# A change to a kernel

A Trainium2 kernel in raw Bass. Each change is traced through the code before it is run; then its result is given, and at the end why.

## The inputs

From the reference program:

~~~python
D_MODEL = 1024
BATCH = 1
SEQ = 256
DEPTH = 2
CHUNK = 64
N_MEM = 256
NORM_EPS = 1e-6
NEG_BIG = -1e30
GATE_CLIP = 60.0
MIX_WIDTH = D_MODEL
POOL_WIDTH = MIX_WIDTH // 2
POOL_WINDOWS = (2, 4, 8, 16)
POOL_GROUPS = len(POOL_WINDOWS)
POOL_GROUP_DIM = POOL_WIDTH // POOL_GROUPS
REC_WIDTH = MIX_WIDTH - POOL_WIDTH
REC_EXPAND = 128
REC_HEADS = REC_WIDTH // REC_EXPAND
REC_HEAD_DIM = REC_WIDTH // REC_HEADS
ATT_HEADS = 16
ATT_HEAD_DIM = MIX_WIDTH // ATT_HEADS
BAND_CHUNKS = 8
BAND = (BAND_CHUNKS + 1) * CHUNK
REL_CLIP = 256
MEM_HEADS = 4
MEM_HEAD_DIM = D_MODEL // MEM_HEADS
FF_DIM = 4 * D_MODEL
N_EVEN = (DEPTH + 1) // 2
N_ODD = DEPTH // 2
N_A_LAYERS = DEPTH // 2
N_B_LAYERS = DEPTH - N_A_LAYERS
HEAD_DIM = 64
SB_HEADS = D_MODEL // HEAD_DIM
SWA_Q_HEADS = D_MODEL // HEAD_DIM
SWA_KV_HEADS = 4
SWA_GROUP = SWA_Q_HEADS // SWA_KV_HEADS
WINDOW = 128
Q_BLOCK = 128
D_FF = 2816
ROPE_THETA = 10000.0
RMS_EPS = 1e-6
FFN_RES_SCALE = 0.5
def setup_inputs(seed=0):
    out = dict(first_inputs(seed))
    for name, value in second_inputs(seed + 1).items():
        if name != "x":
            out[name + "_2"] = value
    return out
def setup_inputs(seed=0):
    import zlib
    import numpy as np
    out = dict(_drawn_inputs(seed))
    spreads = {}
    factors = {'rec_out_gain': 2.774,
     'rel_bias': 4.163,
     'ffn1_norm_2': 8.0,
     'mix_norm_2': 8.0,
     'ffn2_norm_2': 8.0,
     'kv_norm_2': 8.0,
     'swa_sinks_2': 200.0,
     'final_norm_2': 23.749}
    for name, (base, spread) in spreads.items():
        noise = np.random.default_rng([zlib.crc32(name.encode()), seed]).standard_normal(out[name].shape)
        drawn = base * np.exp(spread * noise) if base else spread * noise
        out[name] = __import__('jax').numpy.asarray(drawn.astype(out[name].dtype))
    for name, factor in factors.items():
        out[name] = (out[name] * factor).astype(out[name].dtype)
    return out
~~~

## The kernel

This version passes the check below. Parts that the changes do not touch are left out, as marked.

~~~python
from contextlib import ExitStack
import numpy as np
import concourse.bass as bass
from concourse import mybir
P = 128
S = 256
TB = S // P
D = 1024
KT = D // P
CH = 256
RAW = 3
RING = 3
AHEAD = RING - 1
# ... lines 14 to 16 left out
REL = 256
FF = 4096
DFF = 2816
LEVELS = (64, 32, 16, 8, 4, 2, 1)
POOL_WINDOWS = (2, 4, 8, 16)
GATE_CLIP = 60.0
# ... lines 23 to 28 stand in the diff
CONTEXTS_BEHIND = {5: (0,), 6: (1,), 8: (2,), 9: (3,), 11: (4,), 12: (5,), 13: (6, 7)}
class Counts:
    def __init__(self, norm, rms, xn, turned, x, y, chunk, copied, hid, hid_hi, up, head, ctx, rot):
        self.norm, self.rms, self.xn, self.turned, self.x, self.y = norm, rms, xn, turned, x, y
        self.chunk, self.copied = chunk, copied
        self.hid, self.hid_hi, self.up, self.head, self.ctx, self.rot = hid, hid_hi, up, head, ctx, rot
def constants():
# ... lines 36 to 41 left out
    for m in LEVELS:
        half = (i // m) % 2
        mid = (i // (2 * m)) * 2 * m + m - 1
        tau, tok = i[:, None], i[None, :]
        right = (half[None, :] == 1) & (tau > mid[None, :]) & (tau <= tok)
        left = (half[None, :] == 0) & (tau > tok) & (tau <= mid[None, :])
        span.append(right | left)
        same = (i[:, None] // (2 * m)) == (i[None, :] // (2 * m))
# ... lines 50 to 70 left out
    half = 32
# ... lines 72 to 87 left out
def build(nc, a, out):
# ... lines 89 to 96 left out
    def sb(name, shape, dt=f32):
        return ctx.enter_context(nc.sbuf_tensor(name, shape, dt))
    def sem(name):
        return ctx.enter_context(nc.semaphore(name))
    with ctx:
        raw = sb("raw", [P, RAW, 2048])
        w_hi = sb("w_hi", [P, RING, 2048], f32r)
        w_lo = sb("w_lo", [P, RING, 2048], f32r)
        x = sb("x", [P, TB, D])
        xn = sb("xn", [P, TB, D])
        at_h = sb("at_h", [P, KT, S], f32r)
        at_l = sb("at_l", [P, KT, S], f32r)
# ... lines 109 to 112 left out
        gain = sb("gain", [P, 2, D])
        ident = sb("ident", [P, P])
        zeros = sb("zeros", [P, 512], bf16)
        stat = sb("stat", [P, 8, 2 * N_NORMS])
# ... lines 117 to 120 left out
        Y = ctx.enter_context(nc.psum_tensor("Y", [P, 4, 512], f32))
        C = ctx.enter_context(nc.psum_tensor("C", [P, 4, 512], f32))
# ... lines 123 to 128 left out
        def tiles(ap, n):
            return ap.rearrange("p (a b) -> p a b", a=n)
# ... lines 131 to 135 left out
        scores = room(3 * 4 * P)
        score = [tiles(scores[:, i * 4 * P:(i + 1) * 4 * P], 4) for i in range(3)]
# ... lines 138 to 145 left out
        h_stat = tiles(room(8 * 8), 8)
        pool_w = tiles(room(4 * P), 4)
        flat = "p a b -> p (a b)"
        pool_c = [both[0].rearrange(flat), fall[0]]
        pooled = both[1]
        mem_x = tiles(arena[:, 4 * TB * 512:4 * TB * 512 + TB * D], TB)
# ... lines 152 to 157 stand in the diff
        SEEN = 3 * P
        front = room(2 * SEEN + 4 * S)
        pr_all = room(3 * 2 * SEEN)
        pT_all = room(3 * 2 * S)
        bias = [front[:, 2 * SEEN + i * 2 * S:2 * SEEN + (i + 1) * 2 * S] for i in range(2)]
        sc = [front[:, i * SEEN:(i + 1) * SEEN] for i in range(2)]
# ... lines 164 to 181 left out
        loaded = [sem(f"loaded{i}") for i in range(RAW)]
        hi_split = sem("hi_split")
        lo_split = sem("lo_split")
        chunk_done = sem("chunk_done")
        cols_copied = sem("cols_copied")
        up_used = sem("up_used")
        y_ready = sem("y_ready")
        squared = sem("squared")
        guessed = sem("guessed")
        x_ready = sem("x_ready")
        xn_ready = sem("xn_ready")
# ... lines 193 to 199 stand in the diff
        act_seq = sem("act_seq")
        dve_seq = sem("dve_seq")
        tokens_in = [sem(f"tokens_in{b}") for b in range(TB)]
        mem_in, ident_in = sem("mem_in"), sem("ident_in")
        setup = sem("setup")
# ... lines 205 to 232 left out
        turned, rotated = sem("turned"), sem("rotated")
# ... lines 234 to 246 left out
        def col(name, l, c, off=0):
            first = c * CH + off
            return weight(name, l).rearrange("(k p) n -> p k n", p=P)[:, :, bass.ds(first, CH)]
        def row(name, l, r, off=0):
            return weight(name, l)[bass.ds(r * CH + off, CH), :].rearrange("(k p) n -> p k n", p=P)
        even_cols = [("w_in_ab", 0, c, "T" if c in (2, 3) else "N", "at") for c in (8, 9, 4, 5, 0, 1, 2, 3, 6, 7)]
# ... lines 253 to 276 left out
        gain_rows = [ng[0, 0], a["mem_norm_gain"], *(ng[0, i] for i in range(1, 6)), *(ng[1, i] for i in range(6)),
# ... lines 278 to 331 left out
        before, so_far = [], dict(norm=0, rms=0, xn=0, turned=0, x=0, y=0, chunk=0, copied=0, hid=0,
                                  hid_hi=0, up=0, head=0, ctx=0, rot=0)
# ... lines 334 to 341 left out
        for s, at in before:
# ... lines 343 to 354 left out
        def score_bank(h):
            return C[:, h % 2, :] if h // 2 % 2 == 0 else Y[:, 2 + h % 2, :]
        hid_pairs = [t.rearrange("p a (b c) -> p (a b) c", c=S) for t in (hid_h, hid_l)]
        def att_pair(k, i):
            return hid_pairs[k][:, i, :] if i < 6 else (at_h, at_l)[k][:, i, :]
        def part_bank(i):
            return Y[:, i % 2, :]
        def att_bank(p):
            return Y[:, 2 + p % 2, 0:S] if p < 5 else C[:, (p - 5) % 2, 0:S]
        def ctx_bank(kind, i):
            if kind == "mem":
                return Y[:, i, :] if i < 2 else C[:, i - 2, :]
            return Y[:, i % 2, 0:S] if i < 6 else C[:, i - 6, 0:S]
        block = ctx.enter_context(nc.Block())
        @block.sync
        def _(sp):
            def load(src, slot, at, first=False):
                if not first:
# ... lines 373 to 386 stand in the diff
                    for r in range(4):
                        load(row(s[1], s[2], r), (n + r) % RAW, n + r)
                elif s[0] == "att":
                    for i, (name, l, c, _, _) in enumerate(s[2]):
                        load(col(name, l, c), (n + i) % RAW, n + i)
                    for r in range(4):
                        load(row(s[3], 0, r), (n + 12 + r) % RAW, n + 12 + r)
                elif s[0] == "relu_ff":
                    l, end = s[1], n + 2 * N_REL - 1
                    load(col("w_ff1", l, 0), n % RAW, n)
                    with nc.sync.Fori(0, (N_REL - 1) // 3) as t:
                        for j in range(3):
                            up, down = n + 1 + 2 * j, n + 2 + 2 * j
                            load(col("w_ff1", l, j + 1, t * (3 * CH)), up % RAW, t * 6 + up)
                            load(row("w_ff2", l, j, t * (3 * CH)), down % RAW, t * 6 + down)
                    load(row("w_ff2", l, N_REL - 1), end % RAW, end)
                elif s[0] == "swiglu":
                    wi, wo, l, end = s[1] + "_w_in_2", s[1] + "_w_out_2", s[2], n + 3 * N_GLU - 1
                    load(col(wi, l, 0), n % RAW, n)
                    load(col(wi, l, N_GLU), (n + 1) % RAW, n + 1)
                    with nc.sync.Fori(0, (N_GLU - 1) // 2) as t:
                        for j in range(2):
                            gate = n + 2 + 3 * j
                            load(col(wi, l, j + 1, t * (2 * CH)), gate % RAW, t * 6 + gate)
                            load(col(wi, l, N_GLU + j + 1, t * (2 * CH)), (gate + 1) % RAW, t * 6 + (gate + 1))
                            load(row(wo, l, j, t * (2 * CH)), (gate + 2) % RAW, t * 6 + (gate + 2))
                    load(row(wo, l, N_GLU - 1), end % RAW, end)
                elif s == ("norm", "out"):
                    for b in range(TB):
                        sp.wait_ge(xn_ready, at.xn + b + 1)
                        sp.dma_start(out[0, b * P:(b + 1) * P, :], xn[:, b, :]).then_inc(out_done, 16)
            sp.wait_ge(out_done, 16 * TB)
        @block.gpsimd
        def _(pool):
# ... lines 421 to 426 stand in the diff
                for b, (first, end) in enumerate(SEEN_BLOCKS):
                    p = pair_pr[k % 3][:, :, first:end]
                    share = a_stat[:, 2, 4 * k + b:4 * k + 4:2][:, :, None].broadcast_to([P, 2, end - first])
# ... lines 430 to 435 stand in the diff
                            pool.wait_ge(*gain_done[i - 2])
                        pool.dma_start(gain[:, i % 2, :], gain_rows[i].partition_broadcast(P)).then_inc(gains_in[i % 2], 16)
                if s[0] == "even_cols":
                    pool.dma_start(lb, a["rec_lb_logits"][0].partition_broadcast(P)).then_inc(lb_in, 16)
                    pool.wait_ge(chunk_done, at.chunk + 2)
                    for i in range(2):
                        pool.dma_start(pool_c[i], a["pool"][:, i * 4 * S:(i + 1) * 4 * S]).then_inc(pool_in, 16)
                    pool.wait_ge(chunk_done, at.chunk + 4)
                    for to, src in ((og, a["rec_out_gain"][0].partition_broadcast(P)),
# ... lines 445 to 447 left out
                        pool.dma_start(to, src).then_inc(even_in, 16)
                elif s[0] == "kv_cols":
                    pool.wait_ge(x_ready, at.x)
                    for to, src in ((rope[:, 0, :], a["cos"]), (rope[:, 1, :], a["sin"]), (turn_c, a["turn"]),
                                    (low_c, a["low"]), (high_c, a["high"]), (mask, a["swa"]),
                                    (sinks[:, 0:16], a["swa_sinks_2"][0].partition_broadcast(P))):
                        pool.dma_start(to, src).then_inc(swa_in, 16)
# ... lines 455 to 457 left out
                elif s[0] == "att" and s[1] == "band":
# ... lines 459 to 462 left out
                    def load_bias(p):
# ... lines 464 to 467 left out
                        for q, keys in ((0, S), (64, 192)):
                            src = bass.AP(table.tensor, first + q, [[1, 64], [2 * REL + 1, 2], [1, keys]])
                            pool.dma_start(to[q:q + 64, :, 0:keys], src).then_inc(bias_in[p % 2], 16)
# ... lines 471 to 476 left out
                elif s[0] == "att":
                    pool.wait_ge(x_ready, at.x)
                    for to, src in ((mask[:, 0:P], a["strict"]), (suffix_c, a["suffix"]), (minus_c, a["minus"])):
                        pool.dma_start(to, src).then_inc(stick_in, 16)
                    pool.wait_ge(stick_in, 48)
                    nc.gpsimd.tensor_scalar(unseen_b[:], mask[:, 0:P], -1.0, -NEG, ALU.add, ALU.mult).then_inc(unseen_ready, 1)
                    nc.gpsimd.tensor_copy(ident_b[:], ident[:]).then_inc(unseen_ready, 1)
                    strict = mask[:, None, 0:P].broadcast_to([P, 2, P])
                    for h in range(2 * PAIRS):
                        pool.wait_ge(keep_ready, h + 1)
                        own = tiles(pair_pr[h // 2 % 3][:, h % 2, :], 3)[:, 0:3:2, :]
                        nc.gpsimd.tensor_tensor(own, own, strict, ALU.mult).then_inc(keep_masked, 1)
        @block.scalar
        def _(act):
# ... lines 491 to 497 left out
            def hi(n, t=None):
                if n >= N_CHUNKS:
                    return
                step = (lambda k, v: v) if t is None else (lambda k, v: t * k + v)
                act.wait_ge(loaded[n % RAW], step(6 // RAW * 16, 16 * (n // RAW + 1)))
# ... lines 503 to 508 stand in the diff
                act.wait_ge(squared, j + 1)
                ln = nc.scalar.activation(stat[:, 1, j:j + 1], stat[:, 0, j:j + 1], ACT.Ln, bias=eps[:, 1:2], scale=4.0 / D)
                nc.scalar.activation(stat[:, 3, j:j + 1], stat[:, 0, j:j + 1], ACT.Identity, bias=eps[:, 2:3], scale=-4.0 / D)
                again(ln)
                nc.scalar.activation(stat[:, 2, j:j + 1], stat[:, 1, j:j + 1], ACT.Exp, scale=-0.5).then_inc(guessed, 1)
            def norm_guess(to, at, behind_rows=False):
                for b in range(TB):
                    if behind_rows and b == 1:
                        hi(at.chunk - 1 + AHEAD)
                    if to == "mem":
                        act.wait_ge(mem_in, 16)
                    elif at.x == 0:
                        act.wait_ge(tokens_in[b], 16)
# ... lines 522 to 529 stand in the diff
                                             tiles(banks[:, 2 * b + h, :], 4), ACT.Copy).then_inc(at_hi, 1)
            def norm(to, at, double, behind_rows):
                if to != "same":
                    norm_guess(to, at, behind_rows)
                if double:
                    act.wait_ge(kdup_ready, 1)
                    nc.scalar.activation(kdup, C[:, 2:4, :].rearrange("p a (b c) -> p (a b) c", b=2), ACT.Copy) \
                        .then_inc(kdup_copied, 1)
# ... lines 538 to 548 stand in the diff
                        act.wait_ge(y_ready, at.y)
                    else:
                        if behind_rows:
                            hi(at.chunk - 1 + AHEAD)
                        act.wait_ge(chunk_done, at.chunk)
                    guess(Y[:, 2 * b:2 * b + 2, :], b, at)
            def copied(i, specs, to, at):
                act.wait_ge(chunk_done, at.chunk + i + 1)
                f = ACT.Silu if specs is even_cols and i < 2 else ACT.Copy
                nc.scalar.activation(to[i], tiles(C[:, i % 4, :], 2), f).then_inc(cols_copied, 1)
            def part_copied(i, kind, at):
                act.wait_ge(chunk_done, at.chunk + i + 1)
                to, src, size = qkv_to[i], tiles(part_bank(i), 2), 64 ** -0.5 if PARTS[i][0] == "q" else 1.0
                if kind == "band" and PARTS[i][0] == "q":
                    to, src = backwards(to.rearrange(flat)), tiles(part_bank(i), 4)
                nc.scalar.activation(to, src, ACT.Copy, scale=size).then_inc(cols_copied, 1)
            def meanwhile(specs, to, at, behind_rows):
                then = behind_post(at)
                post(at, behind_rows)
                n = len(specs)
                for i in range(n):
                    hi(at.chunk + i + AHEAD)
                    if n > 2 and i == n - 1:
                        norm_hi("at", then, Y)
                    copied(i, specs, to, at)
                    if i == 0:
                        norm_guess("at", then)
                if n == 2:
                    norm_hi("at", then, Y)
            def cols(specs, to, at):
# ... lines 579 to 584 left out
            def relu_ff(at):
                n = at.chunk
                def units(j, t=None):
                    step = (lambda v: v) if t is None else (lambda v: t * 3 + v)
                    up = n if j == 0 else n + 2 * j - 1
                    act.wait_ge(chunk_done, up + 1 if t is None else t * 6 + (up + 1))
                    nc.scalar.activation(relu[j % 3], C[:, j % 3, :], ACT.Relu).then_inc(cols_copied, 1)
                    act.wait_ge(cols_copied, step(at.copied + j + 1))
# ... lines 593 to 602 left out
            def swiglu(at):
                n = at.chunk
                def gate(j, t=None):
                    step = (lambda k, v: v) if t is None else (lambda k, v: t * k + v)
                    act.wait_ge(chunk_done, step(6, (n if j == 0 else n + 3 * j - 1) + 1))
                    nc.scalar.activation(relu[j % 2], C[:, 2 * (j % 2), :], ACT.Silu).then_inc(cols_copied, 1)
# ... lines 609 to 624 left out
            def contexts(i, at, kind):
# ... lines 626 to 629 left out
                if kind == "mem":
                    nc.scalar.activation(at_h[:, 2 * i:2 * i + 2, :], tiles(ctx_bank(kind, i), 2), ACT.Copy).then_inc(ctx_hi, 1)
                elif kind == "band":
                    nc.scalar.activation(tiles(att_pair(0, i), 2), backwards(att_bank(i)), ACT.Copy).then_inc(ctx_hi, 1)
                elif kind == "stick":
                    nc.scalar.activation(att_pair(0, i), att_bank(i), ACT.Copy).then_inc(ctx_hi, 1)
                else:
                    nc.scalar.activation(at_h[:, i, :], ctx_bank(kind, i), ACT.Copy).then_inc(ctx_hi, 1)
            def softmax(heads, at):
                h0 = at.head
                for i in range(heads + 4):
# ... lines 641 to 649 left out
                    if 2 <= i < heads + 2:
# ... lines 651 to 654 left out
                        nc.scalar.activation(pT[k % 2], C[:, 2 + k % 2, :], ACT.Copy).then_inc(probs_copied, 1)
# ... lines 656 to 704 left out
            def even_cols_(specs, to, at):
                f = f_t.rearrange(flat)
                for i in range(len(specs)):
# ... lines 708 to 729 left out
                    elif i == 8:
                        act.wait_ge(lb_scaled, 1)
                        nc.scalar.activation(xn[:, 0, :], xn[:, 0, :], ACT.Ln, bias=1.0).then_inc(gates_ln, 1)
# ... lines 733 to 736 left out
            def even(at):
# ... lines 738 to 742 left out
                for l in range(1 + len(LEVELS)):
# ... lines 744 to 746 left out
                    bank = 2 * (l % 2)
                    nc.scalar.activation(tiles(fall[l % 2], 2), Y[:, bank:bank + 2, :], ACT.Exp).then_inc(level_exp, 1)
# ... lines 749 to 756 left out
                for b in range(TB):
                    act.wait_ge(rec_turned, b + 1)
                    nc.scalar.activation(at_h[:, 4:8, b * P:(b + 1) * P], tiles(C[:, b, :], 4), ACT.Copy).then_inc(rec_hi, 1)
# ... lines 760 to 790 left out
        def _(dve):
# ... lines 792 to 794 left out
                seq[0] += 1
                ins.then_inc(dve_seq, 1)
                dve.wait_ge(dve_seq, seq[0])
            def lo(n, t=None):
                if n >= N_CHUNKS:
                    return
# ... lines 801 to 806 stand in the diff
                again(V.tensor_scalar(scratch[1], scratch[0], -0.5, 1.5, ALU.mult, ALU.add))
                again(V.tensor_tensor(scratch[2], guess, scratch[1], ALU.mult))
            def rms(b, at):
                j = 2 * at.rms + b
                guess, v4, part, r = (stat[:, k, j:j + 1] for k in (2, 3, 4, 6))
                dve.wait_ge(guessed, j + 1)
                again(V.scalar_tensor_tensor(part, guess, v4, guess, ALU.mult, ALU.mult))
                again(V.scalar_tensor_tensor(r, part, 3.0, guess, ALU.add, ALU.mult))
            def scaled(src, b, at, same=False):
                j = 2 * at.rms + b
                if same:
                    j -= 2
# ... lines 819 to 835 stand in the diff
                        V.tensor_tensor(l[part], tiles(banks[:, 2 * b + k, :], 4), h[part].bitcast(f32),
                                        ALU.subtract).then_inc(at_lo, 1)
            def norm(to, at):
                norm_scale(to, at)
# ... lines 840 to 851 stand in the diff
            def post(at, behind_lo=False):
                for b in range(TB):
                    if behind_lo and b == 1:
                        lo(at.chunk - 1 + AHEAD)
                    again(scaled(Y[:, 2 * b:2 * b + 2, :].rearrange(flat), b, at))
                    V.tensor_tensor(x[:, b, :], x[:, b, :], xn[:, b, :], ALU.add).then_inc(x_ready, 1)
            def meanwhile(n, at):
                then = behind_post(at)
                post(at, True)
                for i in range(n):
                    lo(at.chunk + i + AHEAD)
                    if i == 0:
                        norm_scale("at", then)
                    if i == n - 1:
                        norm_lo("at", then, Y)
            def add(factor, at):
                for b in range(TB):
                    if b == 0:
                        dve.wait_ge(y_ready, at.y)
                    else:
                        dve.wait_ge(chunk_done, at.chunk)
                    V.scalar_tensor_tensor(x[:, b, :], Y[:, 2 * b:2 * b + 2, :].rearrange(flat), factor, x[:, b, :],
                                           ALU.mult, ALU.add).then_inc(x_ready, 1)
# ... lines 875 to 877 left out
            def relu_ff(at):
                n = at.chunk
                def units(j, t=None):
                    dve.wait_ge(hid_hi, at.hid_hi + j + 1 if t is None else t * 3 + (at.hid_hi + j + 1))
                    V.tensor_tensor(hid_l[:, j % 3, :], full[j % 3], hid_h[:, j % 3, :].bitcast(f32),
                                    ALU.subtract).then_inc(hid_lo, 1)
# ... lines 884 to 890 left out
            def swiglu(at):
                n = at.chunk
                def units(j, t=None):
                    step = (lambda k, v: v) if t is None else (lambda k, v: t * k + v)
                    dve.wait_ge(chunk_done, step(6, (n if j == 0 else n + 3 * j - 1) + 2))
                    dve.wait_ge(cols_copied, step(2, at.copied + j + 1))
                    up = C[:, 2 * (j % 2) + 1, :]
                    V.tensor_tensor(full[j % 2], up, relu[j % 2], ALU.mult)
                    V.tensor_tensor(hid_h[:, j % 2, :], up, relu[j % 2], ALU.mult).then_inc(up_used, 1)
                    dve.wait_ge(up_used, step(2, at.up + j + 1))
                    V.tensor_tensor(hid_l[:, j % 2, :], full[j % 2], hid_h[:, j % 2, :].bitcast(f32),
                                    ALU.subtract).then_inc(hid_lo, 1)
# ... lines 903 to 917 left out
            def contexts(i, at, kind):
                dve.wait_ge(ctx_hi, at.ctx + i + 1)
                if kind == "mem":
                    V.tensor_tensor(at_l[:, 2 * i:2 * i + 2, :], tiles(ctx_bank(kind, i), 2),
                                    at_h[:, 2 * i:2 * i + 2, :].bitcast(f32), ALU.subtract).then_inc(ctx_lo, 1)
                elif kind == "band":
                    V.tensor_tensor(tiles(att_pair(1, i), 2), backwards(att_bank(i)), tiles(att_pair(0, i).bitcast(f32), 2),
                                    ALU.subtract).then_inc(ctx_lo, 1)
                elif kind == "stick":
                    V.tensor_tensor(att_pair(1, i), att_bank(i), att_pair(0, i).bitcast(f32), ALU.subtract).then_inc(ctx_lo, 1)
                else:
                    V.tensor_tensor(at_l[:, i, :], ctx_bank(kind, i), at_h[:, i, :].bitcast(f32),
                                    ALU.subtract).then_inc(ctx_lo, 1)
            def softmax(heads, at):
                h0 = at.head
                for i in range(heads + 5):
                    if i < heads:
# ... lines 935 to 940 left out
                        V.tensor_scalar(a_stat[:, 0, two], a_stat[:, 4, two], -0.0625, None, ALU.mult).then_inc(scores_max, 1)
# ... lines 942 to 952 left out
            def maxima(kind, p, at, bank):
# ... lines 954 to 977 left out
                else:
                    V.tensor_scalar(a_stat[:, 0, four], a_stat[:, 4, four], -1.0, None, ALU.mult).then_inc(scores_max, 2)
# ... lines 980 to 1033 left out
            def rope_(t, c, done):
                cos, sin = (rope[:, i:i + 1, :].broadcast_to([P, 2, S]) for i in range(2))
                dve.wait_ge(turned, done + c + 1)
# ... lines 1037 to 1041 left out
            def rope_keys(at):
                dve.wait_ge(swa_in, 16 * 7)
                V.tensor_scalar(sinks[:, 16:32], sinks[:, 0:16], -1.0, None, ALU.mult).then_inc(sink_ready, 1)
                rope_(kT, 0, at.rot - 1)
# ... lines 1046 to 1052 left out
            def even_cols_(n, at):
                f = f_t.rearrange(flat)
                by_block = lambda t: t[:, None, :].broadcast_to([P, TB, 512])
                for i in range(n):
                    lo(at.chunk + i + AHEAD)
                    if i == 0:
                        dve.wait_ge(lb_in, 16)
                        V.tensor_tensor(lb, lb, lb, ALU.subtract).then_inc(lb_shifted, 1)
# ... lines 1061 to 1065 left out
                    elif i == 3:
                        dve.wait_ge(cols_copied, at.copied + 4)
# ... lines 1068 to 1074 left out
                    elif i == 5:
                        dve.wait_ge(even_in, 16 * 7)
                        by_head = g_t.rearrange("p b (h d) -> p (b h) d", h=4)
                        V.tensor_tensor(by_head, by_head, og[:, None, :].broadcast_to([P, 8, P]), ALU.mult).then_inc(gated, 1)
                    elif i == 6:
                        dve.wait_ge(gates_exp, 1)
                        again(V.scalar_tensor_tensor(soft_f, f, 0.0, soft_f, ALU.min, ALU.subtract))
                        V.tensor_tensor(key, soft_f, f, ALU.subtract).then_inc(keys_shared, 1)
                    elif i == 7:
                        V.tensor_tensor(tiles(xn[:, 0, :], 2), tiles(exp_f, 2), by_block(lb), ALU.mult).then_inc(lb_scaled, 1)
                        dve.wait_ge(keys_exp, 1)
                        V.tensor_tensor(tiles(key, 2), tiles(key, 2), by_block(not_lb), ALU.mult).then_inc(keys_ready, 1)
                    elif i == 8:
                        dve.wait_ge(gates_ln, 1)
                        dve.wait_ge(keys_shared, 1)
                        V.tensor_tensor(f, soft_f, xn[:, 0, :], ALU.add).then_inc(decays_ready, 1)
            def even(at):
# ... lines 1092 to 1101 left out
                for l in range(2 + len(LEVELS)):
                    if l < 1 + len(LEVELS):
# ... lines 1104 to 1110 left out
                        V.tensor_tensor(by_half(both[l % 2], 1), by_half(q_d, 1), by_half(decay, 1), ALU.mult).then_inc(level_both, 1)
                    if l >= 1:
                        dve.wait_ge(level_score, l + 1)
                        bank = 2 * (l % 2)
                        if l == 1:
                            V.tensor_copy(score[2], tiles(C[:, bank, :], 4)).then_inc(level_used, 1)
# ... lines 1117 to 1129 left out
                for b in range(TB):
                    r = h_stat[:, 6, 4 * b:4 * b + 4][:, :, None].broadcast_to([P, 4, P])
                    again(V.tensor_tensor(tiles(xn[:, b, 0:512], 4), tiles(C[:, 2 + b, :], 4), r, ALU.mult))
                    V.tensor_tensor(xn[:, b, 0:512], xn[:, b, 0:512], g_t[:, b, :], ALU.mult).then_inc(rec_normed, 1)
                lo(at.chunk + AHEAD)
                for b in range(TB):
                    dve.wait_ge(rec_hi, b + 1)
                    part = (slice(None), slice(4, 8), slice(b * P, (b + 1) * P))
                    V.tensor_tensor(at_l[part], tiles(C[:, b, :], 4), at_h[part].bitcast(f32), ALU.subtract).then_inc(rec_lo, 1)
# ... lines 1139 to 1169 left out
        def _(pe):
            mm = nc.tensor.matmul
            def split_ready(n, t=None):
                pe.wait_ge(lo_split, n + 1 if t is None else t * 6 + (n + 1))
            def col_chunk(n, kind, h, l, bank, t=None, split=None):
                split_ready(n, t)
                if split is not None:
                    pe.wait_ge(at_lo, split + 1)
                wh, wl = (w[:, n % RING, :].rearrange("p (k c) -> p k c", k=KT) for w in (w_hi, w_lo))
                for i in range(2):
                    part = slice(i * P, (i + 1) * P)
                    to = bank[:, i * S:(i + 1) * S]
                    if kind == "T":
                        passes = [((wh[:, k, part], h[:, k, :]), (wh[:, k, part], l[:, k, :]), (wl[:, k, part], h[:, k, :]))
                                  for k in range(KT)]
                    else:
                        passes = [((h[:, k, part], wh[:, k, :]), (h[:, k, part], wl[:, k, :]), (l[:, k, part], wh[:, k, :]))
                                  for k in range(KT)]
                    order = [(k, j) for k in range(KT) for j in range(3)]
                    if split is not None:
                        order = [(k, j) for j in ((0, 2, 1) if kind == "T" else (0, 1, 2)) for k in range(KT)]
                    for step, (k, j) in enumerate(order):
                        if split is not None and step % 4 == 0 and (kind == "N" or i == 0) and step // KT != 1:
# ... lines 1193 to 1198 stand in the diff
                for b in blocks:
                    for k in range(2):
                        part = slice(b * P, (b + 1) * P)
                        for still, moving, j in ((h[k], wh, 0), (h[k], wl, 1), (l[k], wh, 2)):
                            for half in range(2):
                                last = mm(Y[:, 2 * b + half, :], still[:, part], moving[:, k, half * 512:(half + 1) * 512],
                                          start=first and k == 0 and j == 0, stop=end and k == 1 and j == 2)
                    if b == 1:
                        last.then_inc(chunk_done, 1)
                    elif end:
                        last.then_inc(y_ready, 1)
            def cols(specs, at, some=None):
                for i in range(len(specs)) if some is None else some:
                    kind, src = specs[i][3:]
# ... lines 1213 to 1218 stand in the diff
                pe.wait_ge(cols_copied, at.copied)
                cols(specs, at, range(n))
                norm(behind_post(at), Y)
                cols(specs, at, range(n, len(specs)))
            def rows(at, some, of=None):
                def chunk(r, blocks=range(TB)):
                    row_chunk(at.chunk + r, [at_h[:, 2 * r + k, :] for k in range(2)], [at_l[:, 2 * r + k, :] for k in range(2)],
                              r == 0, r == 3, blocks=blocks)
                for r in some:
                    if of is not None:
# ... lines 1229 to 1235 left out
            def norm(at, banks, doubled=False, warm=False):
                for b in range(TB):
# ... lines 1238 to 1241 left out
                    pe.wait_ge(xn_ready, at.xn + b + 1)
# ... lines 1243 to 1258 left out
            def relu_ff(at, same):
# ... lines 1260 to 1262 left out
                def down(j, t=None, end=False):
                    pe.wait_ge(hid_lo, at.hid + j + 1 if t is None else t * 3 + (at.hid + j + 1))
                    row_chunk(n + 2 * N_REL - 1 if end else n + 2 * j + 2, *hidden(j % 3), False, end, t)
                if same:
                    pe.wait_ge(cols_copied, at.copied)
# ... lines 1268 to 1275 left out
            def swiglu(at, same):
# ... lines 1277 to 1280 left out
                def down(j, t=None, end=False):
                    pe.wait_ge(hid_lo, at.hid + j + 1 if t is None else t * 2 + (at.hid + j + 1))
# ... lines 1283 to 1294 left out
            def softmax(heads, at):
                h0 = at.head
                pe.wait_ge(cols_copied, at.copied)
# ... lines 1298 to 1324 left out
            def scores(kind, p, at, bank):
# ... lines 1326 to 1348 left out
            def pairs(at):
                h0 = at.head
                pe.wait_ge(cols_copied, at.copied)
# ... lines 1352 to 1388 left out
            def att(kind, specs, at):
# ... lines 1390 to 1396 left out
                for j in range(14):
                    if j < 12:
                        if j >= 2:
                            pe.wait_ge(cols_copied, c0 + j - 1)
                        col_chunk(n + j, specs[j][3], at_h, at_l, part_bank(j), split=at.turned - 4 if j == 0 else None)
                    else:
                        if j == 12:
                            pe.wait_ge(cols_copied, c0 + 12)
                            pe.wait_ge(ctx_lo, at.ctx + 5)
                        att_rows(j - 12)
                    for p in CONTEXTS_BEHIND.get(j, ()):
                        pe.wait_ge(cols_copied, c0 + PARTS.index(f"v{p // 2}") + 1)
# ... lines 1409 to 1414 left out
                    if j in SCORES_BEHIND:
                        p = SCORES_BEHIND[j]
                        pe.wait_ge(cols_copied, c0 + PARTS.index(f"k{p // 2}") + 1)
# ... lines 1418 to 1431 left out
            def rope_(t, c, at):
                mm(Y[:, c, :], turn_c, halves(t, c), start=True, stop=True).then_inc(turned, 1)
            def rope_keys(at):
                pe.wait_ge(cols_copied, at.copied + 2)
                pe.wait_ge(swa_in, 16 * 7)
                rope_(kT, 0, at)
            def q_cols_(specs, at):
                n = len(specs)
                for i in range(n + 1):
                    if i < n:
                        cols(specs, at, [i])
                    if i >= 1:
                        pe.wait_ge(cols_copied, at.copied + i)
                        rope_(qT, i - 1, at)
            def double(at):
                pe.wait_ge(rotated, at.rot)
                for h in range(4):
                    last = mm(C[:, 2 + h // 2, h % 2 * S:(h % 2 + 1) * S], low_c if h % 2 == 0 else high_c, kT[:, h // 2, :],
                              start=True, stop=True)
                last.then_inc(kdup_ready, 1)
            def even_cols_(specs, at):
                for i in range(len(specs)):
                    cols(specs, at, [i])
                    if i == 3:
                        norm(at, Y)
                    elif i == 6:
                        pe.wait_ge(at_lo, at.turned + 4)
                        pe.wait_ge(pool_in, 32)
                        pe.wait_ge(cols_copied, at.copied + 6)
                        for g in range(4):
                            for b in range(TB):
                                table = pool_c[g // 2][:, (g % 2 * 2 + b) * S:(g % 2 * 2 + b + 1) * S]
                                last = mm(Y[:, 2 + g // 2, g % 2 * S:(g % 2 + 1) * S], u_t[:, b, g * P:(g + 1) * P], table,
                                          start=b == 0, stop=b == 1)
                        last.then_inc(pool_ready, 1)
                    elif i == 8:
                        pe.wait_ge(keys_ready, 1)
                        for b in range(TB):
                            for h in range(4):
                                last = nc.tensor.transpose(Y[:, b, h * P:(h + 1) * P], tiles(key, 8)[:, 4 * b + h, :], ident[:])
# ... lines 1472 to 1478 left out
            def even(at):
                pe.wait_ge(decays_ready, 1)
                pe.wait_ge(keys_copied, 1)
                for l in range(2 + len(LEVELS)):
# ... lines 1483 to 1494 left out
                    if l == 0:
                        pe.wait_ge(cols_copied, at.copied)
                        for b in range(TB):
                            part = slice(b * P, (b + 1) * P)
# ... lines 1499 to 1501 left out
                    if l >= 1:
# ... lines 1503 to 1505 left out
                        bank = 2 * (l % 2)
# ... lines 1507 to 1514 left out
                for b in range(TB):
                    for h in range(4):
                        head = slice(h * P, (h + 1) * P)
                        if b == 1:
                            mm(C[:, 2 + b, head], score[2][:, h, :], v_t[:, 0, head], start=True, stop=False)
                        last = mm(C[:, 2 + b, head], score[b][:, h, :], v_t[:, b, head], start=b == 0, stop=True)
                last.then_inc(rec_ready, 1)
                rows(at, range(2))
                for b in range(TB):
                    pe.wait_ge(rec_normed, b + 1)
                    for h in range(4):
                        last = nc.tensor.transpose(C[:, b, h * P:(h + 1) * P], xn[:, b, h * P:(h + 1) * P], ident[:])
                    last.then_inc(rec_turned, 1)
                pe.wait_ge(rec_lo, TB)
            pe.wait_ge(ident_in, 16)
            pe.wait_ge(setup, 1)
# ... lines 1531 to 1536 stand in the diff
                    elif last[0] == "add":
                        stay_warm(WARM_ADD)
                    if after[0] in ("relu_ff", "swiglu") and s[1] != "same":
                        clear_y(at)
                    if s[1] == "same":
                        pe.wait_ge(cols_copied, at.copied)
                    if len(s) > 2:
                        double(at)
                    norm(at, C, len(s) > 2, s[1] == "at")
# ... lines 1546 to 1589 left out
~~~

## The check

Each version is built for the chip and then run in the instruction-level simulator with its race detector on. The run must end, and the outputs must be finite and agree with the reference within bounds. A version can fail by a data race, a semaphore race, a deadlock, NaN or inf, wrong values, a read of memory that it has not written, or a refusal by the build. The simulator fills memory that was never written with NaN and refuses most reads of bytes that still belong to an earlier tile.

## Change 1, to the kernel above

~~~diff
--- before.py
+++ after.py
@@ -23,6 +23,7 @@
 N_NORMS = 24
 WARM_START, WARM_POST, WARM_ADD, WARM_BLOCK = 20, 26, 10, 3
 PAIRS = 8
+HALVED = 2
 PARTS = ("v0", "q0", "k0", "q1", "k1", "q2", "k2", "v1", "q3", "k3", "v2", "v3")
 SCORES_BEHIND = {3: 0, 4: 1, 5: 2, 6: 3, 7: 4, 8: 5, 10: 6, 11: 7}
 TURNS_BEHIND = {4: 0, 5: 1, 6: 2, 7: 3, 8: 4, 9: 5, 11: 6, 12: 7}
@@ -152,6 +153,7 @@
         exp_f = k_d.rearrange(flat)
         soft_f = fall[1]
         key = scores[:, 0:TB * 512]
+        first_row, first_ones = scores[0:1, 0:D], scores[0:1, D:D + P]
         room(0, 0)
         qT, kT = (tiles(room(8 * S), 8) for _ in range(2))
         vt = tiles(room(TB * D), TB)
@@ -193,7 +195,8 @@
         xt_ready = sem("xt_ready")
         at_hi = sem("at_hi")
         at_lo = sem("at_lo")
-        first_gain_in = sem("first_gain_in")
+        first_gain_in, first_ones_set, first_gain_ready = sem("first_gain_in"), sem("first_ones_set"), sem("first_gain_ready")
+        front_in, front_hi, front_lo = sem("front_in"), sem("front_hi"), sem("front_lo")
         gains_in = [sem(f"gains_in{i}") for i in range(2)]
         hid_hi = sem("hid_hi")
         hid_lo = sem("hid_lo")
@@ -373,14 +376,21 @@
                     sp.wait_ge(lo_split, at - RAW + 1)
                 sp.dma_start(raw[:, slot, :].rearrange("p (k n) -> p k n", k=src.shape[1]), src) \
                     .then_inc(loaded[slot], 16)
+            def load_halves(src, n):
+                to = raw[:, n, :].rearrange("p (k n) -> p k n", k=KT)
+                sp.dma_start(to[:, 0:4, :], src[:, 0:4, :]).then_inc(front_in, 16)
+                sp.dma_start(to[:, 4:8, :], src[:, 4:8, :]).then_inc(loaded[n], 16)
+            sp.dma_start(first_row, gain_rows[0][None, :]).then_inc(first_gain_in, 16)
             for b in range(TB):
                 sp.dma_start(x[:, b, :], a["x"][0, b * P:(b + 1) * P, :]).then_inc(tokens_in[b], 16)
-            sp.dma_start(gain[:, 0, :], gain_rows[0].partition_broadcast(P)).then_inc(first_gain_in, 16)
             for s, at in before:
                 n = at.chunk
                 if s[0] in ("cols", "even_cols", "q_cols", "kv_cols", "meanwhile"):
                     for i, (name, l, c, _, _) in enumerate(s[1]):
-                        load(col(name, l, c), (n + i) % RAW, n + i, n + i < RAW)
+                        if n + i < HALVED:
+                            load_halves(col(name, l, c), n + i)
+                        else:
+                            load(col(name, l, c), (n + i) % RAW, n + i, n + i < RAW)
                         if s[0] == "even_cols" and i == RAW:
                             sp.dma_start(mem_x, a["mem"][0].rearrange("(b p) d -> p b d", p=P)).then_inc(mem_in, 16)
                 elif s[0] == "rows":
@@ -421,6 +431,7 @@
             for i, factor in enumerate((1, 4, -4)):
                 nc.gpsimd.memset(eps[:, i:i + 1], factor * EPS)
             nc.gpsimd.memset(zeros[:], 0.0).then_inc(setup, 1)
+            nc.gpsimd.memset(first_ones, 1.0).then_inc(first_ones_set, 1)
             pool.dma_start(ident[:], a["ident"]).then_inc(ident_in, 16)
             def scale(k, share_no):
                 pool.wait_ge(shares_ready, share_no)
@@ -430,6 +441,8 @@
                     last = nc.gpsimd.tensor_tensor(p, p, share, ALU.mult)
                 last.then_inc(probs_scaled, 2)
             for s, at in before:
+                if s[0] == "even_cols":
+                    pool.wait_ge(front_hi, HALVED)
                 if s[0] in ("norm", "post", "even_cols", "meanwhile") and at.norm > 0:
                     for i in range(at.norm, at.norm + (2 if s[0] == "meanwhile" else 1)):
                         if i >= 2:
@@ -503,6 +516,12 @@
                 if n >= RING:
                     act.wait_ge(chunk_done, step(6, n - RING + 1))
                 nc.scalar.activation(w_hi[:, n % RING, :], raw[:, n % RAW, :], ACT.Copy).then_inc(hi_split, 1)
+            def hi_front(n):
+                act.wait_ge(front_in, 16 * (n + 1))
+                nc.scalar.activation(w_hi[:, n, 0:1024], raw[:, n, 0:1024], ACT.Copy).then_inc(front_hi, 1)
+            def hi_back(n):
+                act.wait_ge(loaded[n], 16)
+                nc.scalar.activation(w_hi[:, n, 1024:2048], raw[:, n, 1024:2048], ACT.Copy).then_inc(hi_split, 1)
             def guess(src, b, at):
                 j = 2 * at.rms + b
                 nc.scalar.activation(xn[:, b, :], src, ACT.Square, accum_out=stat[:, 0, j:j + 1]).then_inc(squared, 1)
@@ -522,8 +541,8 @@
                     else:
                         act.wait_ge(x_ready, at.x - 1 + b)
                     guess(mem_x[:, b, :] if to == "mem" else x[:, b, :], b, at)
-            def norm_hi(to, at, banks):
-                for b in range(TB):
+            def norm_hi(to, at, banks, blocks=range(TB)):
+                for b in blocks:
                     for h in range(2):
                         act.wait_ge(xt_ready, at.turned + 2 * b + h + 1)
                         nc.scalar.activation((mem_h if to == "mem" else at_h)[:, 4 * h:4 * h + 4, b * P:(b + 1) * P],
@@ -538,11 +557,14 @@
                 if to == "out":
                     return
                 if at.chunk == 0:
-                    hi(0)
-                norm_hi(to, at, C)
-                if at.chunk == 0:
-                    for n in range(1, AHEAD):
-                        hi(n)
+                    hi_front(0)
+                    norm_hi(to, at, C, [0])
+                    hi_back(0)
+                    norm_hi(to, at, C, [1])
+                    hi_front(1)
+                    hi_back(1)
+                else:
+                    norm_hi(to, at, C)
             def post(at, behind_rows):
                 for b in range(TB):
                     if b == 0:
@@ -801,6 +823,14 @@
                 dve.wait_ge(hi_split, n + 1 if t is None else t * 6 + (n + 1))
                 V.tensor_tensor(w_lo[:, n % RING, :], raw[:, n % RAW, :], w_hi[:, n % RING, :].bitcast(f32),
                                 ALU.subtract).then_inc(lo_split, 1)
+            def lo_front(n):
+                dve.wait_ge(front_hi, n + 1)
+                V.tensor_tensor(w_lo[:, n, 0:1024], raw[:, n, 0:1024], w_hi[:, n, 0:1024].bitcast(f32),
+                                ALU.subtract).then_inc(front_lo, 1)
+            def lo_back(n):
+                dve.wait_ge(hi_split, n + 1)
+                V.tensor_tensor(w_lo[:, n, 1024:2048], raw[:, n, 1024:2048], w_hi[:, n, 1024:2048].bitcast(f32),
+                                ALU.subtract).then_inc(lo_split, 1)
             def newton(guess, mean, scratch):
                 again(V.tensor_tensor(scratch[0], guess, guess, ALU.mult))
                 again(V.tensor_tensor(scratch[0], scratch[0], mean, ALU.mult))
@@ -819,17 +849,17 @@
                 else:
                     rms(b, at)
                 if at.norm == 0:
-                    dve.wait_ge(first_gain_in, 16)
-                else:
-                    dve.wait_ge(gains_in[at.norm % 2], 16 * ((at.norm + 1) // 2))
+                    dve.wait_ge(first_gain_ready, 1)
+                    return V.scalar_tensor_tensor(xn[:, b, :], src, stat[:, 6, j:j + 1], Y[:, 0:2, :].rearrange(flat), ALU.mult, ALU.mult)
+                dve.wait_ge(gains_in[at.norm % 2], 16 * ((at.norm + 1) // 2))
                 return V.scalar_tensor_tensor(xn[:, b, :], src, stat[:, 6, j:j + 1], gain[:, at.norm % 2, :], ALU.mult, ALU.mult)
             def norm_scale(to, at):
                 for b in range(TB):
                     src = mem_x[:, b, :] if to == "mem" else x[:, b, :]
                     scaled(src, b, at, to == "same").then_inc(xn_ready, 1)
-            def norm_lo(to, at, banks):
+            def norm_lo(to, at, banks, blocks=range(TB)):
                 h, l = (mem_h, mem_l) if to == "mem" else (at_h, at_l)
-                for b in range(TB):
+                for b in blocks:
                     for k in range(2):
                         dve.wait_ge(at_hi, at.turned + 2 * b + k + 1)
                         part = (slice(None), slice(4 * k, 4 * k + 4), slice(b * P, (b + 1) * P))
@@ -840,12 +870,15 @@
                 if to == "out":
                     return
                 if at.chunk == 0:
-                    lo(0)
-                norm_lo(to, at, C)
-                if at.chunk == 0:
-                    for n in range(1, AHEAD):
-                        lo(n)
-                elif to == "at":
+                    lo_front(0)
+                    norm_lo(to, at, C, [0])
+                    lo_back(0)
+                    norm_lo(to, at, C, [1])
+                    lo_front(1)
+                    lo_back(1)
+                else:
+                    norm_lo(to, at, C)
+                if to == "at" and at.chunk > 0:
                     lo(at.chunk - 1 + AHEAD)
                 else:
                     rope_keys(at)
@@ -1193,6 +1226,20 @@
                             pe.wait_ge(at_hi if step < KT else at_lo, split + (2 * i if kind == "N" else 2) + k // 4 + 1)
                         last = mm(to, *passes[k][j], start=step == 0, stop=step == 3 * KT - 1)
                 last.then_inc(chunk_done, 1)
+            def col_halves(n, bank, split=None):
+                wh, wl = (w[:, n, :].rearrange("p (k c) -> p k c", k=KT) for w in (w_hi, w_lo))
+                for i in range(2):
+                    part = slice(i * P, (i + 1) * P)
+                    for step, (half, j) in enumerate(((0, 0), (0, 1), (0, 2), (1, 0), (1, 2), (1, 1))):
+                        ready = (((front_hi, n + 1), (front_lo, n + 1)), ((hi_split, n + 1), (lo_split, n + 1)))[half][j == 1]
+                        pe.wait_ge(*ready)
+                        if split is not None:
+                            pe.wait_ge(at_lo if j == 2 or step == 0 else at_hi, split + 2 * i + half + 1)
+                        for k in range(4 * half, 4 * half + 4):
+                            still, moving = ((at_h, wh), (at_h, wl), (at_l, wh))[j]
+                            last = mm(bank[:, i * S:(i + 1) * S], still[:, k, part], moving[:, k, :],
+                                      start=step == 0 and k == 0, stop=step == 5 and k == KT - 1)
+                last.then_inc(chunk_done, 1)
             def row_chunk(n, h, l, first, end, t=None, blocks=range(TB)):
                 split_ready(n, t)
                 wh, wl = (w[:, n % RING, :].rearrange("p (k c) -> p k c", k=2) for w in (w_hi, w_lo))
@@ -1213,6 +1260,9 @@
                     if i >= 4:
                         pe.wait_ge(cols_copied, at.copied + i - 3)
                     h, l = (mem_h, mem_l) if src == "mem" else (at_h, at_l)
+                    if at.chunk + i < HALVED:
+                        col_halves(i, C[:, i, :], split=at.turned - 4 if i == 0 else None)
+                        continue
                     col_chunk(at.chunk + i, kind, h, l, C[:, i % 4, :], split=at.turned - 4 if src == "at" and i == 0 else None)
             def meanwhile(specs, at):
                 n = len(specs) if len(specs) == 2 else len(specs) - 1
@@ -1531,6 +1581,11 @@
             for (s, at), last, after in zip(before, [None] + net, net[1:] + [None]):
                 if s[0] == "norm" and s[1] != "out":
                     if last is None:
+                        pe.wait_ge(first_ones_set, 1)
+                        pe.wait_ge(first_gain_in, 16)
+                        for k in range(2):
+                            gained = mm(Y[:, k, :], first_ones, first_row[:, k * 512:(k + 1) * 512], start=True, stop=True)
+                        gained.then_inc(first_gain_ready, 1)
                         stay_warm(WARM_START)
                     elif last[0] == "post":
                         stay_warm(WARM_POST)
~~~

### Trace

1. The hunks, in order.
 - Constant `HALVED = 2`.
 - `first_row` and `first_ones`, views of `scores` on partition 0, 1024 and 128 columns.
 - New semaphores `first_ones_set`, `first_gain_ready`, `front_in`, `front_hi`, `front_lo`.
 - SP: the gain comes as one row; chunks 0 and 1 load as two halves (`front_in`, then `loaded[n]`).
 - Pool: a memset of `first_ones`; a wait on `front_hi` at even_cols.
 - ACT: `hi_front`, `hi_back`; `norm_hi` takes `blocks`; `norm` at chunk 0 is re-ordered.
 - DVE: `lo_front`, `lo_back`; the first scale reads Y banks 0 and 1; `norm_lo` takes `blocks`; the tail of `norm` is rewritten.
 - PE: `col_halves`; its call in `cols`; two matmuls that broadcast the gain into Y.

2. Gain broadcast. SP writes `first_row` and adds 16 to `first_gain_in`; Pool writes `first_ones` and sets `first_ones_set` to 1. PE waits for both, then issues two matmuls with K=1, M=128, N=512: each output is 2 KiB, one bank. The row operands both start at partition 0. `gained` increments on the second, and the Trainium skill (TensorE) states that matmuls complete in program order, so the one increment covers both banks. DVE waits `first_gain_ready >= 1`, then runs `scalar_tensor_tensor` with x in SBUF and one tensor in PSUM; the PSUM page allows one PSUM tensor input. Which banks `stay_warm(WARM_START)` writes is in left-out lines, so a bank meeting with this read is neither shown nor excluded.

3. SP loads. For n=0, 64 columns do not enter: a chunk is `[P, 8, 256]`; the front 4 k-tiles are columns 0:1024 of `raw[:, 0, :]`, the back 1024:2048. `front_in` gets 16 per chunk. Can `front_in >= 16` be met by increments of chunk 1? `hi_front(0)` waits `16 * 1`; chunks 0 and 1 both add to `front_in`, with up to 16 engines posting each. The DMA page warns that two DMAs in flight on one semaphore can fill a count early. Chunk 1's front DMA is issued with no wait after chunk 0's back DMA, so a total of 16 can mix increments of both. This is a possible semaphore ambiguity on the hardware; whether the checker's model posts a DMA's 16 separately is not shown. It is noted as a second-rank suspicion.

4. ACT at chunk 0: `hi_front(0)` (front_hi 1), blocks [0], `hi_back(0)` (hi_split 1), blocks [1], `hi_front(1)` (front_hi 2), `hi_back(1)` (hi_split 2). The old code ran hi(0) and, with AHEAD=2, hi(1): also hi_split 2. The totals agree.

5. DVE splits at chunk 0: `lo_front(0)` waits front_hi 1, norm_lo [0] waits at_hi 1 and 2, `lo_back(0)` waits hi_split 1, norm_lo [1] waits at_hi 3 and 4, `lo_front(1)` waits front_hi 2, `lo_back(1)` waits hi_split 2. Every ACT increment needed precedes in ACT's own order, so no cycle lies here. lo_split ends at 2, as before.

6. PE `col_halves(0)`, split 0 when `at.turned` is 4. For i=0: (0,0) waits front_hi 1 and at_lo 1; (0,1) front_lo 1 and at_hi 1; (0,2) at_lo 1; (1,0) hi_split 1 and at_hi 2; (1,2) at_lo 2; (1,1) lo_split 1. For i=1 the values are 3 and 4. Writers of k-tiles 0:4 of block 0 are at_hi 1 and at_lo 1; they match. Start is true only at step 0, k 0, for each half bank; the second half's `first_mm` clears bits after the first half's group is complete, so no partial sum is lost.

7. Pool's wait `front_hi >= 2` at even_cols. It is met by ACT's `hi_front(1)`, which depends on chunk 1's front load and on xt_ready 4, not on Pool's later work. It closes.

8. The tail of DVE `norm`. Before:
 `if at.chunk == 0: ... lo(n)` / `elif to == "at": lo(at.chunk - 1 + AHEAD)` / `else: rope_keys(at)`.
 After:
 `if to == "at" and at.chunk > 0:` / `lo(at.chunk - 1 + AHEAD)` / `else:` / `rope_keys(at)`.
 Question: which branch does the first norm take? `so_far` starts with `chunk=0`, and PE's branch `if last is None` under `s[0] == "norm"` shows that the first entry can be a norm; `at.norm == 0` and `at.chunk == 0` hold for it. `at.chunk > 0` is false, so the `else` is taken whatever `to` is. The old chain excluded chunk 0 from that branch.

9. What `rope_keys` does at that point. Its first line is `dve.wait_ge(swa_in, 16 * 7)`, that is 112. `swa_in` is incremented in the printed code only by Pool under `elif s[0] == "kv_cols"`, seven DMAs of 16, after `pool.wait_ge(x_ready, at.x)`. Could that be satisfied while DVE stands still? kv_cols belongs to the second program's layers, after even_cols and posts; `x_ready` is incremented by DVE in `post` and `add`, so at.x there is above 0. Pool also has to pass even_cols first, where it waits for chunk_done values.

10. The other engines by hand: PE can run `col_halves(0)` and `col_halves(1)`, since lo_split reaches 2 before DVE stops. For chunk 2, `split_ready(2)` waits lo_split 3, which only `lo(2)` gives; `lo(2)` is in DVE's even_cols_ loop, behind the wait. PE stops. Pool in even_cols passes chunk_done 2, then waits chunk_done 4, which never comes. So Pool never reaches kv_cols, swa_in stays at 0, and DVE waits for 112. The cycle is DVE to Pool to PE to DVE.

11. Does a line close it? `to == "out"` returns early, but the first norm cannot be it, as chunk 0 needs its splits. Nothing between the `else` and `rope_keys(at)` guards the chunk; the next definition follows.

12. Ranking. The stop of step 10 does not depend on timing: it occurs on every schedule, since DVE's wait has no reachable increment. The shared `front_in` of step 3 and the unseen banks of `stay_warm` are only possible faults. The forecast is that the run stops with DVE waiting on `swa_in` in the first norm: a deadlock.

Verdict before the run: it deadlocks (chance of passing: 3 in 100).

### Result

The version failed with a semaphore race.

~~~text
SemaphoreRace: Activation (I-843) waits for semaphore $119 front_in >= 16, which can be met by SP (I-55) (incremented it to 16) and also by SP (I-57) (incremented it to 32): on hardware the wait may pass after either.
~~~

## Trying a fix

Step 3 names it: `front_in >= 16` in `hi_front(0)` can be met by SP I-55 or I-57, the front loads of chunks 0 and 1. Each needs its own semaphore. Steps 8 to 10 hold too: `rope_keys` must skip chunk 0.

~~~diff
--- before.py
+++ after.py
@@ -197,5 +197,6 @@
         at_lo = sem("at_lo")
         first_gain_in, first_ones_set, first_gain_ready = sem("first_gain_in"), sem("first_ones_set"), sem("first_gain_ready")
-        front_in, front_hi, front_lo = sem("front_in"), sem("front_hi"), sem("front_lo")
+        front_in = [sem(f"front_in{i}") for i in range(HALVED)]
+        front_hi, front_lo = sem("front_hi"), sem("front_lo")
         gains_in = [sem(f"gains_in{i}") for i in range(2)]
         hid_hi = sem("hid_hi")
@@ -379,5 +380,5 @@
             def load_halves(src, n):
                 to = raw[:, n, :].rearrange("p (k n) -> p k n", k=KT)
-                sp.dma_start(to[:, 0:4, :], src[:, 0:4, :]).then_inc(front_in, 16)
+                sp.dma_start(to[:, 0:4, :], src[:, 0:4, :]).then_inc(front_in[n], 16)
                 sp.dma_start(to[:, 4:8, :], src[:, 4:8, :]).then_inc(loaded[n], 16)
             sp.dma_start(first_row, gain_rows[0][None, :]).then_inc(first_gain_in, 16)
@@ -518,5 +519,5 @@
                 nc.scalar.activation(w_hi[:, n % RING, :], raw[:, n % RAW, :], ACT.Copy).then_inc(hi_split, 1)
             def hi_front(n):
-                act.wait_ge(front_in, 16 * (n + 1))
+                act.wait_ge(front_in[n], 16)
                 nc.scalar.activation(w_hi[:, n, 0:1024], raw[:, n, 0:1024], ACT.Copy).then_inc(front_hi, 1)
             def hi_back(n):
@@ -879,5 +880,7 @@
                 else:
                     norm_lo(to, at, C)
-                if to == "at" and at.chunk > 0:
+                if at.chunk == 0:
+                    return
+                if to == "at":
                     lo(at.chunk - 1 + AHEAD)
                 else:
~~~

Each `front_in[n]` receives one DMA's 16, so a wait for 16 has a single source. The early return restores the old exclusion of chunk 0, and DVE goes on to `lo(2)`. The patch costs one more semaphore, which likely fits the 256 on the core, of which some are reserved. The larger doubt is whether the left-out `stay_warm` writes Y bank 0 or 1, which DVE reads for the gain. A pass is the likelier result. Chance of passing: 82 in 100.

The patched version passed the check.

The pass confirms the two edits together; neither was tested alone, so the hang of steps 8 to 10 is not proven by a run, and no chip ran it. The patch cures the race and gives up no overlap: SP still issues both front loads with no wait between them. The forecast's doubt about `stay_warm` and its "likely fits the 256" rested on left-out lines; the check showed a fault in neither.

## Why change 1 failed

A wait for at least a count of increments by DMAs in flight is safe from an uncounted increment only if that increment is ordered after the wait or after the increments it counted. Chunk 1's front DMA is ordered after neither. The Trainium skill's DMA page asks for one semaphore per in-flight slot, and records stale partitions on trn2, in one test program, so a chip could be harmed as well. Before the change, `loaded[slot]` was one per slot, and reuse waited on `lo_split`.

The trace in hindsight. Step 3 found the place and the mechanism, then demoted it: "whether the checker's model posts a DMA's 16 separately is not shown". That question did not matter, because the complete 16 of chunk 1's front DMA also meets the wait, and SP's code puts no order between the two DMAs.

Step 12 ranked it as "only possible" and placed the hang first. ACT's first `front_in` wait comes ahead of the hang, which needs DVE to have finished `lo_back(1)`.

The hang of steps 8 to 10 follows from the printed branch, where `else` with `at.chunk` 0 reaches `rope_keys(at)`, but no run showed it. The patched version cannot take that path, since it returns at chunk 0.

To carry over. When several DMAs in flight raise one semaphore, a wait for fewer than all of their increments is a race, however each 16 is posted, unless the uncounted increments are ordered after the wait or after the counted ones. Give DMAs that are awaited separately their own semaphores; a shared one is safe where the wait is for the full sum, as in `dve.wait_ge(swa_in, 16 * 7)`.
